# A change to a kernel

A Trainium2 kernel in raw Bass. Each change is traced through the code before it is run; then its result is given, and at the end why.

## The inputs

From the reference program:

~~~python
D_MODEL = 1024
BATCH = 1
SEQ = 256
DEPTH = 2
MOBA_HEADS = 8
HEAD_DIM = D_MODEL // MOBA_HEADS
ROT_DIM = HEAD_DIM // 4
ROPE_THETA = 500000.0
MOBA_BLOCK = 256
MOBA_TOPK = 3
MOBA_Q_CHUNK = 32
DSA_HEADS = 8
DSA_KV_HEADS = 2
DSA_TOPK_MAX = 256
DSA_Q_CHUNK = 128
IDX_HEADS = 8
IDX_DIM = 64
IDX_ROT_DIM = IDX_DIM // 4
D_FF = -(-8 * D_MODEL // (3 * 256)) * 256
MOBA_W = MOBA_HEADS * HEAD_DIM
DSA_QW = DSA_HEADS * HEAD_DIM
DSA_KVW = DSA_KV_HEADS * HEAD_DIM
IDX_QW = IDX_HEADS * IDX_DIM
IN_SIZES = (MOBA_W, MOBA_W, MOBA_W, DSA_QW, DSA_KVW, DSA_KVW, IDX_QW, IDX_DIM, IDX_HEADS, D_MODEL, D_MODEL)
N_IN = 3 * MOBA_W + DSA_QW + 2 * DSA_KVW + IDX_QW + IDX_DIM + IDX_HEADS + 2 * D_MODEL
N_MOD = 6
NORM_EPS = 1e-6
NEG_INF = -1e30
kernel_name = "hybrid_moba_dsa_gated_block"
_drawn_inputs = setup_inputs
def setup_inputs(seed: int = 0) -> dict:
    key = jax.random.key(seed)
    ks = jax.random.split(key, 16)
    f32 = jnp.float32
    x = jax.random.normal(ks[0], (BATCH, SEQ, D_MODEL), f32)
    c = jax.random.normal(ks[1], (BATCH, D_MODEL), f32)
    offset = jax.random.randint(ks[2], (BATCH, 1), 0, 4096, dtype=jnp.int32)
    positions = (offset + jnp.arange(SEQ, dtype=jnp.int32)[None, :]).astype(jnp.int32)
    def nrm(k, shape, fan_in):
        return jax.random.normal(k, shape, f32) * (fan_in ** -0.5)
    def gain(k):
        return 1.0 + 0.05 * jax.random.normal(k, (DEPTH, D_MODEL), f32)
    return {
        "x": x,
        "c": c,
        "positions": positions,
        "w_ada": nrm(ks[3], (DEPTH, D_MODEL, N_MOD * D_MODEL), D_MODEL),
        "b_ada": 0.01 * jax.random.normal(ks[4], (DEPTH, N_MOD * D_MODEL), f32),
        "g_pre_mix": gain(ks[5]),
        "g_post_mix": gain(ks[6]),
        "w_in": nrm(ks[7], (DEPTH, D_MODEL, N_IN), D_MODEL),
        "w_out": nrm(ks[8], (DEPTH, D_MODEL, D_MODEL), D_MODEL),
        "g_pre_ffn": gain(ks[9]),
        "g_post_ffn": gain(ks[10]),
        "w_gate": nrm(ks[11], (DEPTH, D_MODEL, D_FF), D_MODEL),
        "w_up": nrm(ks[12], (DEPTH, D_MODEL, D_FF), D_MODEL),
        "w_down": nrm(ks[13], (DEPTH, D_FF, D_MODEL), D_FF),
    }
def setup_inputs(seed=0):
    import zlib
    import numpy as np
    out = dict(_drawn_inputs(seed))
    spreads = {}
    factors = {}
    for name, (base, spread) in spreads.items():
        noise = np.random.default_rng([zlib.crc32(name.encode()), seed]).standard_normal(out[name].shape)
        drawn = base * np.exp(spread * noise) if base else spread * noise
        out[name] = __import__('jax').numpy.asarray(drawn.astype(out[name].dtype))
    for name, factor in factors.items():
        out[name] = (out[name] * factor).astype(out[name].dtype)
    return out
~~~

## The kernel

This version passes the check below. Parts that the changes do not touch are left out, as marked.

~~~python
from contextlib import ExitStack
import numpy as np
import concourse.bass as bass
from concourse import mybir
P = 128
D = 1024
SEQ = 256
DEPTH = 2
TT = SEQ // P
KT = D // P
DH = 128
HALF = DH // 4 // 2
IH, IDH = 8, 64
IHALF = IDH // 4 // 2
FF = 2816
N_TOP = SEQ // 4
THETA = 500000.0
EPS = 1e-6
NEG = -1e30
TAKEN = -3e38
SCALE = DH ** -0.5
KV_HEADS = 2
UNIT = 2048
SMALL = IDH + IH
HALF_QI = IH * IDH // 2
FIRST_COLS = (SMALL + HALF_QI, HALF_QI)
N_CHUNK = 15
FIRST_HEAD = 3
HEAD_CHUNKS = ([(False, h) for h in range(4)] + [(True, 0), (False, 4), (True, 2), (False, 5)]
               + [(True, 4), (False, 6), (True, 6), (False, 7)])
N_FF = FF // 256
OUT_UNIT = 1 + 2 * (N_CHUNK - 1)
FFN_UNIT = OUT_UNIT + KT // 2
UNITS = FFN_UNIT + 3 * N_FF
RAW, RING = 3, 5
PIECE = 1024
PARTS = 6
ADA_RING = 2
PAIRS = KT // 2
FIRST_ORDER = (("scale", 0), ("unit", 0), ("small", 0), ("shift", 0), ("shift", 1), ("unit", 1),
# ... lines 41 to 43 left out
N_CONST = P + 3 * P + HALF
# ... lines 45 to 47 left out
ALU = mybir.AluOpType
ACT = mybir.ActivationFunctionType
SH1, SC1, GT1, SH2, SC2, GT2 = range(6)
def up_unit(j):
    return FFN_UNIT + (3 * j - 1 if j else 0)
def down_unit(j):
    return FFN_UNIT + (3 * j + 4 if j < N_FF - 1 else 3 * j + 2)
def chunk_units(l, c):
    if c > 1:
        return [2 * c - 1, 2 * c]
    return ([0, 2], [1])[c] if l == 0 else ([0, 1], [2])[c]
def unit_cols(l, u):
    return KT // 2 * FIRST_COLS[0] if u in chunk_units(l, 0) else UNIT
def two_pi_parts():
    rest, parts = 2 * np.pi, []
    for low in (9, 21, 33, 45):
        part = np.floor(rest * 2.0 ** low) / 2.0 ** low
        parts.append(float(part))
        rest -= part
    return parts
RSQRT_BITS = float(0x5F3759DF - 2 ** 22 - 2 ** 31)
NEWTON = 3
ROOT_K = 0.375 ** 0.5
ROUND = 1.5 * 2.0 ** 23
PI_IN = 3.1415925
SPLITS = {2: [u + RING for u in (0, 1, 2)], 3: [u + RING for u in (3, 4)]} \
    | {s: [u + RING for u in chunk_units(0, s - 1)] for s in range(4, N_CHUNK + 1)} \
    | {N_CHUNK + 1: [OUT_UNIT + RING]}
MADE = [p for l in range(DEPTH) for p in (
    (l, GT1), (l, SC2), (l, SH2), (l, GT2), (l + 1, SC1), (l + 1, SH1))][:PARTS * DEPTH - 2]
MIX_PIECES = {1: (2, 0)} | {s: (1, 1) for s in (2, 3, 4)} | {s: (1, 0) for s in (5, 6, 7)} \
    | {s: (1, 1) for s in range(8, 14)} | {14: (1, 0)}
FIRST_PIECES = MIX_PIECES | {1: (0, 0), 9: (2, 1), 13: (2, 1)}
MIX_TABLES = ((8, 12), (5, 11))
def mix_pieces(l, s):
    return (MIX_PIECES if l else FIRST_PIECES).get(s, (0, 0))
TOP_STEPS = range(5, 5 + N_TOP // 16)
def ffn_pieces(l):
    if l + 1 < DEPTH:
        return (0, 2, 3, 3, 3, 3, 3, 3, 2, 2, 0), (4, 8)
    return (1, 1, 1, 1, 1, 1, 1, 1, 0, 0, 0), (9,)
def up_splits(j):
    ahead = [OUT_UNIT + i + RING for i in (1, 2, 3)] if j == 0 else [down_unit(j - 2) + RING] if j > 1 else []
    return ahead, [up_unit(j) + RING, up_unit(j) + 1 + RING]
FIRST_FILL = (4, 5, 8)
FFN_FILL, TURN_FILL = 7, 1
NORMS = [(-1, False, "x", t) for t in range(TT)] + [n for l in range(DEPTH) for n in (
    (l, mid, of, t) for mid in (True, False) for t in range(TT) for of in ("yx" if mid or l + 1 < DEPTH else "y"))]
def squares(n, half=1):
    return n + 1 if n < TT else TT + 2 * (n - TT) + half + 1
def last_norm(n):
    return max((m for m in range(n) if NORMS[m][3] == NORMS[n][3]), default=None)
ATTENDED = [(dsa, h + b) for dsa, h in HEAD_CHUNKS for b in range(1 + dsa)]
HEADS = len(ATTENDED)
def hybrid_decoder_trunk(nc, x_in, c_in, pos_in, const_in, c_row, cols_in, scale_first, shift_first, w_ada, b_ada, gains, w_stream, out):
    with ExitStack() as ctx:
        def sb(name, shape, dt=F32):
            return ctx.enter_context(nc.sbuf_tensor(name, shape, dt))
        def sem(name):
            return ctx.enter_context(nc.semaphore(name))
        ps = ctx.enter_context(nc.psum_tensor("ps", [P, 8, 512], F32))
        QKT, SCO, PTB, OUT = 4, 5, 6, 7
        sb("to_whole_kilobytes", [P, 96])
        minus = sb("minus", [P, P], F32R)
        raw = sb("raw", [P, RAW, UNIT])
        w_hi = sb("w_hi", [P, RING, UNIT], F32R)
# ... lines 114 to 116 left out
        t_hi = sb("t_hi", [P, KT, SEQ], F32R)
# ... lines 118 to 122 left out
        scale_t, shift_t, gate_t, acc = (wide_t[:, i, :] for i in range(4))
        tables = (gate_t, scale_t, shift_t)
        pj = sb("pj", [P, 3, TT, 512])
        hbuf = pj[:, :, :, :].rearrange("p b t n -> p b (t n)")
# ... lines 127 to 153 left out
        cols = sb("cols", [P, 3, KT])
# ... lines 155 to 169 left out
        root = sb("root", [P, TT])
# ... lines 171 to 199 left out
        s_root = sem("root_taken")
# ... lines 201 to 212 left out
        s_act_hi = sem("act_hi_split")
        s_sq = sem("squares_summed")
# ... lines 215 to 227 left out
        s_dve = sem("dve_chain")
# ... lines 229 to 238 left out
        s_y = sem("sublayer_out")
# ... lines 240 to 254 left out
        N_MM, N_ROPE, N_QT, N_TURN, N_SPLIT = 2 * N_CHUNK, N_CHUNK, N_CHUNK - 2, 12 + 2 * N_FF, 12 + 2 * N_FF
# ... lines 256 to 259 left out
        def piece_at(n):
            return ada[:, n % ADA_RING, :], s_ada[n % ADA_RING], 16 * (n // ADA_RING + 1)
        def mm_no(c, t):
            return 2 * t + c + 1 if c < 2 else 2 * c + t + 1
        def turn_no(kind, i):
            return {"h1": -4, "mix": 0, "h2": 4, "m": 8}[kind] + i + 1
        def chunk_bank(l, c, t):
            return SCO if (l, c, t) == (0, 2, 0) else (c % 2) + 2 * t
        def mix_at(m, t, i):
            if i < 2:
                return m[:, i, :, :].rearrange("p k (t n) -> p (k t) n", t=TT)
            return t[:, 4 * (i - 2):4 * (i - 2) + 4, P:2 * P]
        def is_head(c):
            return FIRST_HEAD <= c < N_CHUNK
        def is_pair(c):
            return is_head(c) and HEAD_CHUNKS[c - FIRST_HEAD][0]
        def vhead(c, b=0):
            dsa, h = HEAD_CHUNKS[c - FIRST_HEAD]
            return ATTENDED.index((dsa, h + b))
        def last_head(c):
            return vhead(c, 1 if is_pair(c) else 0)
# ... lines 281 to 283 left out
        N_USED = len(used_units[0])
        def y_no(l, mid, t, half=1):
            return 2 * (4 * l + (0 if mid else 2) + t) + half + 1
        def xup_no(l, mid, t, half=1):
            return 2 * (4 * l + (0 if mid else 2) + t) + half + 1
        def wait_rstd(eng, n):
            eng.wait_ge(s_rstd, n + 1)
        def wait_multiplied(eng, U):
            l, u = U // UNITS, U % UNITS
            if u in used_units[l]:
                eng.wait_ge(s_used, l * N_USED + used_units[l].index(u) + 1)
            elif u < OUT_UNIT:
                c = [chunk_units(l, c)[-1] for c in range(N_CHUNK)].index(u)
                eng.wait_ge(s_mm, l * N_MM + mm_no(c, 1))
            elif u == FFN_UNIT - 1:
                eng.wait_ge(s_y, y_no(l, True, 1))
            elif u == UNITS - 1:
                eng.wait_ge(s_y, y_no(l, False, 1))
            else:
                j = [up_unit(j) + 1 for j in range(N_FF)].index(u)
# ... lines 304 to 306 left out
        def _(sp):
            pieces = [0]
            def load_unit(l, u):
                U = l * UNITS + u
                if U >= DEPTH * UNITS:
                    return
                if U >= RAW:
                    sp.wait_ge(s_lo, U - RAW + 1)
                n = unit_cols(U // UNITS, U % UNITS)
                sp.dma_start(raw[:, U % RAW, 0:n], w_stream[U // UNITS, U % UNITS, :, 0:n]).then_inc(s_raw[U % RAW], 16)
            def load_pieces(count):
                for _ in range(count):
                    n = pieces[0]
                    l, part = MADE[n // KT]
                    dst, landed, _ = piece_at(n)
                    if n >= ADA_RING:
                        sp.wait_ge(s_adause, n - ADA_RING + 1)
                    k = n % KT
                    sp.dma_start(dst, w_ada[l, k * P:(k + 1) * P, part * D:(part + 1) * D]).then_inc(landed, 16)
                    pieces[0] += 1
# ... lines 327 to 375 left out
        def _(pool):
            links = [0]
            def link(ins):
                ins.then_inc(s_pool, 1)
                links[0] += 1
                pool.wait_ge(s_pool, links[0])
            zeroed = [0]
            def seed(buf, l, part, landed):
                nc.gpsimd.memset(buf[:, :], 0.0).then_inc(s_zero, 1)
                zeroed[0] += 1
                pool.wait_ge(s_zero, zeroed[0])
                pool.dma_start(buf[0:1, :], b_ada[l:l + 1, part * D:(part + 1) * D]).then_inc(landed, 16)
            def reduce(n, i):
                pool.wait_ge(s_adause, KT * (n + 1))
                for half in range(2):
                    cols = slice(512 * half, 512 * half + 512)
                    nc.gpsimd.partition_all_reduce(acc[:, cols], tables[i][:, cols], P,
                                                   bass.bass_isa.ReduceOp.add).then_inc(s_reduced, 1)
                    pool.wait_ge(s_reduced, 2 * n + half + 1)
            def finish(n, i, l, which):
                reduce(n, i)
                pool.dma_start(tables[i][:, :], gains[which, l:l + 1, :].broadcast_to([P, D])).then_inc(s_gain, 16)
            def finish_shift(n, done):
                reduce(n, 2)
                nc.gpsimd.tensor_copy(shift_t[:, :], acc[:, :]).then_inc(s_shift, 1)
                pool.wait_ge(s_shift, done)
# ... lines 402 to 464 left out
        def _(act):
            def split_hi(l, u, part=None):
                U = l * UNITS + u
# ... lines 468 to 478 left out
            def copy_chunk(l, c, t):
                act.wait_ge(s_mm, l * N_MM + mm_no(c, t))
                src = ps[:, chunk_bank(l, c, t), :]
                if c < 2 and l:
                    act.wait_ge(s_turn, l * N_TURN + turn_no("h1", 3))
                if c == 0:
                    nc.scalar.activation(kiw[:, t, :], src[:, 0:SMALL], ACT.Copy)
# ... lines 486 to 508 left out
            def softmax_exp(l, v):
                n = l * HEADS + v
                act.wait_ge(s_ttr, n + 1)
                if n:
                    act.wait_ge(s_prT, n)
                if n > 1:
                    act.wait_ge(s_gated, n - 1)
                nc.scalar.activation(prob[:, 0:P], sx[:, 0:P], ACT.Exp, bias=nmax[:, v % 2, 0:1], scale=-1.0,
                                     accum_out=rsum[:, v % 2, 0:1])
                nc.scalar.activation(prob[:, P:3 * P], sx[:, P:3 * P], ACT.Exp, bias=nmax[:, v % 2, 1:2], scale=-1.0,
                                     accum_out=rsum[:, v % 2, 1:2]).then_inc(s_exp, 1)
            def copy_probT(l, v):
                act.wait_ge(s_prT, l * HEADS + v + 1)
                if v:
                    act.wait_ge(s_av, l * HEADS + v)
                else:
                    act.wait_ge(s_iacc, 4 * l + 4)
                nc.scalar.activation(probT, ps[:, PTB, 0:3 * P], ACT.Copy).then_inc(s_pT, 1)
            def copy_qkT(l, c):
                act.wait_ge(s_qT, l * N_QT + c - 1)
                if c == 2:
                    nc.scalar.activation(kbT[:, :], ps[:, QKT, :], ACT.Copy).then_inc(s_qkT, 1)
                    return
                if c > FIRST_HEAD:
                    act.wait_ge(s_sco, l * HEADS + last_head(c - 1) + 1)
                nc.scalar.activation(qkT[:, :], ps[:, QKT, :], ACT.Copy).then_inc(s_qkT, 1)
            def copy_index(l):
                act.wait_ge(s_iT, l * 3 + 1)
                nc.scalar.activation(kiT[:, :], ps[:, OUT, 0:SEQ], ACT.Copy).then_inc(s_iqk, 1)
                for i, bank in enumerate((QKT, PTB)):
                    act.wait_ge(s_iT, l * 3 + 2 + i)
                    nc.scalar.activation(region[:, 512 * i:512 * i + 512], ps[:, bank, :], ACT.Copy).then_inc(s_iqk, 1)
            def rectify(l, i):
                act.wait_ge(s_logit, 4 * l + i + 1)
                if i:
                    act.wait_ge(s_iacc, 4 * l + i)
                for b, bank in enumerate((SCO, OUT)):
                    ins = nc.scalar.activation(relu[:, b, :], ps[:, bank, 0:3 * P], ACT.Relu, scale=float(IDH) ** -0.5)
                ins.then_inc(s_relu, 1)
            def act_hi(l, kind, i, dst, src):
                act.wait_ge(s_turn, l * N_TURN + turn_no(kind, i))
                nc.scalar.activation(dst, src, ACT.Copy).then_inc(s_act_hi, 1)
            def h_hi(l, kind, t):
                for i in range(2):
                    act_hi(l, kind, 2 * t + i, t_hi[:, 4 * i:4 * i + 4, t * P:(t + 1) * P],
                           ps[:, PTB + i, :].rearrange("p (k n) -> p k n", k=4))
            def h_rest(l, kind):
                for i in range(2):
                    act.wait_ge(s_taken, 4 * l + (2 if kind == "h2" else 0) + i - 1)
                    nc.scalar.activation(t_lo[:, 4 * i:4 * i + 4, 0:P], ps[:, PTB + i, :].rearrange("p (k n) -> p k n", k=4),
                                         ACT.Copy).then_inc(s_act_lo, 1)
            def mix_hi(l, i):
                act_hi(l, "mix", i, mix_at(m_hi, t_hi, i), ps[:, QKT, :].rearrange("p (k n) -> p k n", k=4))
            def m_hi_split(l, j, t):
                if j > 1:
                    wait_multiplied(act, l * UNITS + down_unit(j - 2))
                act_hi(l, "m", 2 * j + t, m_hi[:, j % 2, :, t * P:(t + 1) * P],
                       ps[:, PTB + t, 0:256].rearrange("p (k n) -> p k n", k=2))
            def sum_squares(n):
                l, mid, of, t = NORMS[n]
                if l < 0:
                    act.wait_ge(s_x, 16)
                if n > 1:
                    wait_rstd(act, last_norm(n))
                if n:
                    act.wait_ge(s_sq, squares(n - 1))
                if l < 0:
                    nc.scalar.activation(ps[:, 0:2, :].rearrange("p b n -> p (b n)"), x[:, t, :], ACT.Square,
                                         scale=(2.0 * D) ** -0.5, accum_out=ssq[:, t, 0:1]).then_inc(s_sq, 1)
                    return
                for half in range(2):
                    cols = slice(512 * half, 512 * half + 512)
                    if of == "y":
                        act.wait_ge(s_y, y_no(l, mid, t, half))
                    else:
                        act.wait_ge(s_xup, xup_no(l, mid, t, half))
                    nc.scalar.activation(junk[:, cols], ps[:, 2 * t + half, :] if of == "y" else x[:, t, cols], ACT.Square,
                                         scale=float(D) ** -0.5, accum_out=ssq[:, t, half:half + 1]).then_inc(s_sq, 1)
                act.wait_ge(s_sq, squares(n))
                act.wait_ge(s_base, n - TT + 1)
                nc.scalar.activation(root[:, t:t + 1], ssq[:, t, 1:2], ACT.Sqrt, bias=base[:, t:t + 1]).then_inc(s_root, 1)
            def call_root(count):
                if count == 0:
                    act.wait_ge(s_ones, 1)
                else:
                    act.wait_ge(s_called, count)
                nc.scalar.activation(called[:, :], ones[:, 0:1], ACT.Sqrt).then_inc(s_called, 1)
            def border(l, mid):
                to, kind = (l, "h2") if mid else (l + 1, "h1")
                own = [n for n, norm in enumerate(NORMS) if norm[:2] == (l, mid)]
                for n in own:
                    if l >= 0 and NORMS[n][2:] == ("x", 1):
                        h_hi(to, kind, 0)
                        h_rest(to, kind)
                    sum_squares(n)
                if l >= 0 and to < DEPTH:
                    h_hi(to, kind, 1)
            def first_hi(k):
                act.wait_ge(s_first_cols, k + 1)
                if k > 1:
                    act.wait_ge(s_first_lo, k - 1)
                nc.scalar.activation(ffn_m[:, k % 2, :], ps[:, QKT + k % 4, 0:SEQ], ACT.Identity,
                                     bias=first_shift[:, 1, k:k + 1], scale=first_scale[:, k:k + 1]).then_inc(s_first_h, 1)
                act.wait_ge(s_first_h, k + 1)
                nc.scalar.activation(t_hi[:, k, :], ffn_m[:, k % 2, :], ACT.Copy).then_inc(s_first_hi, 1)
            def copy_rows(p):
                act.wait_ge(s_rows, p + 1)
                nc.scalar.activation(scale_rows[p % 2], ps[:, QKT + 2 * p % 4, 2 * P:4 * P], ACT.Copy).then_inc(s_rows_sb, 1)
# ... lines 617 to 622 left out
            wait_rstd(act, 0)
            nc.scalar.activation(hbuf[:, 0, :], x[:, 0, :], ACT.Copy, scale=rstd[:, 0:1]).then_inc(s_xn, 1)
            copy_rows(0)
            act.wait_ge(s_c_wide, 1)
            nc.scalar.activation(c_rows, ps[:, PTB:PTB + 2, :].rearrange("p b n -> p (b n)"), ACT.Silu).then_inc(s_c_rows, 1)
            split_hi(0, 0)
            first_hi(0)
# ... lines 630 to 644 left out
            act.wait_ge(s_ident, 16)
            nc.scalar.activation(minus[:, :], ident, ACT.Copy, scale=-1.0).then_inc(s_minus, 1)
            for l in range(DEPTH):
                copy_chunk(l, 0, 0)
# ... lines 649 to 732 left out
        def _(dve):
            links = [0]
            def link(ins):
                ins.then_inc(s_dve, 1)
                links[0] += 1
                dve.wait_ge(s_dve, links[0])
            def split_lo(l, u, part=None, made=None):
                U = l * UNITS + u
# ... lines 741 to 744 left out
                if part:
                    a = n // 2
                    dve.wait_ge(part, u - RAW + 1)
                    nc.vector.tensor_tensor(w_lo[:, U % RING, 0:a], raw[:, U % RAW, 0:a],
                                            w_hi[:, U % RING, 0:a].bitcast(F32), ALU.subtract).then_inc(made, 1)
                dve.wait_ge(s_hi, U + 1)
                nc.vector.tensor_tensor(w_lo[:, U % RING, a:n], raw[:, U % RAW, a:n],
                                        w_hi[:, U % RING, a:n].bitcast(F32), ALU.subtract).then_inc(s_lo, 1)
            def split_lo_half(l, u, half):
                U = l * UNITS + u
                cols = slice(half * UNIT // 2, (half + 1) * UNIT // 2)
                dve.wait_ge(s_hi, U + 1)
                ins = nc.vector.tensor_tensor(w_lo[:, U % RING, cols], raw[:, U % RAW, cols],
                                              w_hi[:, U % RING, cols].bitcast(F32), ALU.subtract)
                if half:
                    ins.then_inc(s_lo, 1)
# ... lines 761 to 775 left out
            def first_rms():
                tiles = [(rms[:, t, 0:1], rstd[:, t:t + 1], rms[:, t, 1:2], ssq[:, t, 0:1]) for t in range(TT)]
                done = [0, 0]
                def linked(t, ins):
                    ins.then_inc(s_dve, 1)
                    links[0] += 1
                    done[t] = links[0]
                for t, (u, y, e, sq) in enumerate(tiles):
                    linked(t, nc.vector.tensor_scalar(u, sq, EPS / 2, None, ALU.add))
                for t, (u, y, e, sq) in enumerate(tiles):
                    dve.wait_ge(s_dve, done[t])
                    linked(t, nc.vector.tensor_scalar(y.bitcast(I32), u.bitcast(I32), -0.5, RSQRT_BITS, ALU.mult, ALU.add))
                for step in range(NEWTON):
                    for t, (u, y, e, sq) in enumerate(tiles):
                        dve.wait_ge(s_dve, done[t])
                        linked(t, nc.vector.scalar_tensor_tensor(out=e, in0=y, scalar=u, in1=y, op0=ALU.mult, op1=ALU.mult))
                    for t, (u, y, e, sq) in enumerate(tiles):
                        dve.wait_ge(s_dve, done[t])
                        ins = nc.vector.scalar_tensor_tensor(out=y, in0=e, scalar=1.5, in1=y, op0=ALU.subtract, op1=ALU.mult)
                        if step < NEWTON - 1:
# ... lines 796 to 798 left out
            def first_sums(k):
                dve.wait_ge(s_shift_in[k % 4], 16 * (k // 4 + 1))
                if k:
                    dve.wait_ge(s_first_sh, k)
                nc.vector.tensor_tensor_reduce(junk, shift_at[k % 4], c_rows, 1.0, 0.0, ALU.mult, ALU.add,
                                               first_shift[:, 0, k:k + 1]).then_inc(s_first_sh, 1)
            def first_columns(k):
                dve.wait_ge(s_mod, k + 1)
                nc.vector.tensor_scalar(first_scale[:, k:k + 1], ps[:, QKT + k % 4, SEQ:SEQ + 1], cols[:, 1, k:k + 1],
                                        cols[:, 0, k:k + 1], ALU.add, ALU.mult)
                dve.wait_ge(s_first_sh, k + 1)
                nc.vector.tensor_tensor(first_shift[:, 1, k:k + 1], first_shift[:, 0, k:k + 1], cols[:, 2, k:k + 1],
                                        ALU.add).then_inc(s_first_cols, 1)
            def first_lo(k):
                dve.wait_ge(s_first_hi, k + 1)
                nc.vector.tensor_tensor(t_lo[:, k, :], ffn_m[:, k % 2, :], t_hi[:, k, :].bitcast(F32),
                                        ALU.subtract).then_inc(s_first_lo, 1)
            def make_table(n):
                table, extra = ((gate_t, 0.0), (scale_t, 1.0))[(n - 1) % 2]
                dve.wait_ge(s_gain, 16 * n)
                nc.vector.scalar_tensor_tensor(out=table[:, :], in0=acc[:, :], scalar=extra, in1=table[:, :],
                                               op0=ALU.add, op1=ALU.mult).then_inc(s_table, 1)
# ... lines 821 to 863 left out
            def mask_scores(l, v):
                n = l * HEADS + v
                dve.wait_ge(s_sco, n + 1)
                if n:
                    dve.wait_ge(s_exp, n)
                m = keep if ATTENDED[v][0] else causal
                for t, cols in enumerate((slice(0, P), slice(P, 3 * P))):
                    ins = nc.vector.tensor_tensor_reduce(sx[:, cols], ps[:, SCO, cols], m[:, cols], -SCALE, 3e38,
                                                         ALU.add, ALU.min, nmax[:, v % 2, t:t + 1])
                ins.then_inc(s_ttr, 1)
# ... lines 874 to 907 left out
            def take_top(last):
                for t, cols in enumerate((slice(0, P), slice(P, 3 * P))):
                    ins = nc.vector.max(max8[:, t, :], score[:, cols])
                link(ins)
                for t, cols in enumerate((slice(0, P), slice(P, 3 * P))):
                    ins = nc.vector.match_replace(score[:, cols], max8[:, t, :], score[:, cols], TAKEN)
                link(ins)
                if last:
                    link(nc.vector.tensor_scalar(keep[:, :], score[:, :], 0.5 * TAKEN, NEG, ALU.is_gt, ALU.mult))
                    link(nc.vector.tensor_tensor(keep[:, :], keep[:, :], causal, ALU.add))
            def act_lo(l, kind, i, dst, src, hi):
                dve.wait_ge(s_act_hi, l * N_SPLIT + turn_no(kind, i))
                nc.vector.tensor_tensor(dst, src, hi.bitcast(F32), ALU.subtract).then_inc(s_act_lo, 1)
            def h_lo(l, kind):
                t = 1
                for i in range(2):
                    at = (slice(None), slice(4 * i, 4 * i + 4), slice(t * P, (t + 1) * P))
                    act_lo(l, kind, 2 * t + i, t_lo[at], ps[:, PTB + i, :].rearrange("p (k n) -> p k n", k=4), t_hi[at])
            def mix_lo(l, i):
                act_lo(l, "mix", i, mix_at(m_lo, t_lo, i), ps[:, QKT, :].rearrange("p (k n) -> p k n", k=4),
                       mix_at(m_hi, t_hi, i))
            def m_lo_split(l, j, t):
                at = (slice(None), j % 2, slice(None), slice(t * P, (t + 1) * P))
                act_lo(l, "m", 2 * j + t, m_lo[at], ps[:, PTB + t, 0:256].rearrange("p (k n) -> p k n", k=2), m_hi[at])
            def scaled(l, mid, t):
                dve.wait_ge(s_xup, xup_no(l, mid, t))
                for half in range(2):
                    cols = slice(512 * half, 512 * half + 512)
                    nc.vector.tensor_tensor(hbuf[:, t, cols], x[:, t, cols], scale_t[:, cols], ALU.mult).then_inc(s_dve, 1)
                    links[0] += 1
                    if half == 0:
                        first_half(NORMS.index((l, mid, "x", t)))
                made[t] = links[0]
            def normed(l, mid, t):
                inverse_root(NORMS.index((l, mid, "x", t)))
                wait_rstd(dve, NORMS.index((l, mid, "x", t)))
                dve.wait_ge(s_dve, made[t])
                for i in range(2):
                    cols = slice(512 * i, 512 * i + 512)
                    shift = shift_t[:, cols]
                    nc.vector.scalar_tensor_tensor(out=hbuf[:, t, cols], in0=hbuf[:, t, cols],
                                                   scalar=rstd[:, t:t + 1], in1=shift,
                                                   op0=ALU.mult, op1=ALU.add).then_inc(s_h, 1)
                    if i == 0 and t == 0:
                        first_half(NORMS.index((l, mid, "y", 1)))
            def first_half(n):
                t = NORMS[n][3]
                dve.wait_ge(s_sq, squares(n, 0))
                nc.vector.tensor_scalar(base[:, t:t + 1], ssq[:, t, 0:1], EPS, None, ALU.add).then_inc(s_base, 1)
            def negated_squares(n):
                t = NORMS[n][3]
                dve.wait_ge(s_sq, squares(n))
                dve.wait_ge(s_base, n - TT + 1)
                nc.vector.tensor_scalar(rms[:, t, 0:1], ssq[:, t, 1:2], base[:, t:t + 1], -ROOT_K, ALU.add,
                                        ALU.mult).then_inc(s_dve, 1)
                links[0] += 1
            def inverse_root(n):
                t = NORMS[n][3]
                negated_squares(n)
                dve.wait_ge(s_root, n - TT + 1)
                nc.vector.reciprocal(rstd[:, t:t + 1], root[:, t:t + 1]).then_inc(s_dve, 1)
                links[0] += 1
                dve.wait_ge(s_dve, links[0])
                corrected(t)
            def corrected(t):
                u, e, y = rms[:, t, 0:1], rms[:, t, 1:2], rstd[:, t:t + 1]
                link(nc.vector.scalar_tensor_tensor(out=e, in0=y, scalar=u, in1=y, op0=ALU.mult, op1=ALU.mult))
                link(nc.vector.scalar_tensor_tensor(out=e, in0=e, scalar=1.25 / ROOT_K, in1=e, op0=ALU.add, op1=ALU.mult))
                nc.vector.scalar_tensor_tensor(out=y, in0=e, scalar=1.875, in1=y, op0=ALU.add, op1=ALU.mult).then_inc(s_rstd, 1)
            def gated(l, mid, t):
                n = NORMS.index((l, mid, "y", t))
                if t == 0 or l + 1 == DEPTH and not mid:
                    first_half(n)
                y = rstd[:, t:t + 1]
                ready = t == 1 and (mid or l + 1 < DEPTH)
                if ready:
                    negated_squares(n)
                    summed = links[0]
                for half in range(2):
                    cols = slice(512 * half, 512 * half + 512)
                    dve.wait_ge(s_sq, squares(n, half))
                    nc.vector.tensor_tensor(hbuf[:, t, cols], ps[:, 2 * t + half, :], gate_t[:, cols],
                                            ALU.mult).then_inc(s_dve, 1)
                    links[0] += 1
                    if half == 0:
                        if not ready:
                            negated_squares(n)
                            summed = links[0]
                        else:
                            dve.wait_ge(s_root, n - TT + 1)
                            nc.vector.reciprocal(y, root[:, t:t + 1]).then_inc(s_dve, 1)
                            links[0] += 1
                            summed = links[0]
                made[t] = links[0]
                if not ready:
                    dve.wait_ge(s_root, n - TT + 1)
                    nc.vector.reciprocal(y, root[:, t:t + 1]).then_inc(s_dve, 1)
                    links[0] += 1
                    summed = links[0]
                dve.wait_ge(s_dve, summed)
                corrected(t)
            def added(l, mid, t):
                wait_rstd(dve, NORMS.index((l, mid, "y", t)))
                dve.wait_ge(s_dve, made[t])
                if not mid and l + 1 == DEPTH:
                    for i in range(2):
                        cols = slice(512 * i, 512 * i + 512)
                        nc.vector.scalar_tensor_tensor(out=x[:, t, cols], in0=hbuf[:, t, cols], scalar=rstd[:, t:t + 1],
                                                       in1=x[:, t, cols], op0=ALU.mult, op1=ALU.add).then_inc(s_final, 1)
                    return
                for i in range(2):
                    cols = slice(512 * i, 512 * i + 512)
                    nc.vector.scalar_tensor_tensor(out=x[:, t, cols], in0=hbuf[:, t, cols], scalar=rstd[:, t:t + 1],
                                                   in1=x[:, t, cols], op0=ALU.mult, op1=ALU.add).then_inc(s_xup, 1)
            made = [0, 0]
            def border(l, mid):
                to, kind = (l, "h2") if mid else (l + 1, "h1")
# ... lines 1025 to 1045 left out
            nc.vector.tensor_tensor_reduce(junk, x[:, 1, :], x[:, 1, :], 0.5 / D, 0.0, ALU.mult, ALU.add,
                                           ssq[:, 1, 0:1]).then_inc(s_sq, 1)
            dve.wait_ge(s_sq, TT)
            first_rms()
            wait_rstd(dve, 1)
            nc.vector.tensor_scalar(hbuf[:, 1, :], x[:, 1, :], rstd[:, 1:2], None, ALU.mult).then_inc(s_xn, 1)
            dve.wait_ge(s_cols, 16)
            link(nc.vector.tensor_scalar(cols[:, 1, :], cols[:, 1, :], 1.0, None, ALU.add))
# ... lines 1054 to 1084 left out
            for l in range(DEPTH):
# ... lines 1086 to 1135 left out
                for j in range(N_FF):
# ... lines 1137 to 1143 left out
                    for t in range(TT):
# ... lines 1145 to 1150 left out
                        if j:
                            dve.wait_ge(s_turn, l * N_TURN + turn_no("m", 2 * (j - 1) + t))
                        nc.vector.tensor_tensor(ffn_m[:, t, :], ffn_s[:, t, :], ps[:, QKT + t, 256:512],
                                                ALU.mult).then_inc(s_m, 1)
# ... lines 1155 to 1168 left out
                border(l, False)
        @block.tensor
        def _(pe):
            def product(dst, hi, lo, w_h, w_l, first, last):
                nc.tensor.matmul(dst, hi, w_h, start=first, stop=False)
                nc.tensor.matmul(dst, hi, w_l, start=False, stop=False)
                return nc.tensor.matmul(dst, lo, w_h, start=False, stop=last)
            def hi_then_lo(l, kind, t, dst, cols, unit):
                for part in ("hi", "lo"):
                    for k in range(KT):
                        U, a = l * UNITS + unit(k), (k % 4) * cols
                        if k % 4 == 0:
                            if part == "hi":
                                pe.wait_ge(s_act_hi, l * N_SPLIT + turn_no(kind, 2 * t + k // 4))
                                if t == 0:
                                    pe.wait_ge(s_lo, U + 1)
                            else:
                                pe.wait_ge(s_act_lo, l * N_SPLIT + turn_no(kind, 2 * t + k // 4))
                        w_h, w_l = w_hi[:, U % RING, a:a + cols], w_lo[:, U % RING, a:a + cols]
                        if part == "hi":
                            if t == 0 and k in (0, 4):
                                pe.wait_ge(s_minus, 1)
                                nc.tensor.matmul(ps[:, PTB + k // 4, :], minus[:, :], t_hi[:, k:k + 4, 0:P],
                                                 start=False, stop=True, skip_group_check=True).then_inc(s_taken, 1)
                            nc.tensor.matmul(dst, t_hi[:, k, t * P:(t + 1) * P], w_h, start=k == 0, stop=False)
                            nc.tensor.matmul(dst, t_hi[:, k, t * P:(t + 1) * P], w_l, start=False, stop=False)
                        else:
                            ins = nc.tensor.matmul(dst, t_lo[:, k, t * P:(t + 1) * P], w_h, start=False, stop=k == KT - 1)
                            if t == 1 and k == 3:
                                ins.then_inc(s_used, 1)
                return ins
            def project(l, c, t, between=None):
                units = chunk_units(l, c)
                cols = FIRST_COLS[c] if c < 2 else 512
                bank = chunk_bank(l, c, t)
# ... lines 1204 to 1213 left out
                for k in range(KT):
                    U = l * UNITS + units[k // per]
# ... lines 1216 to 1225 left out
            def down(l, u, t, hi, lo, first, last, between=None):
                U = l * UNITS + u
                pe.wait_ge(s_lo, U + 1)
                for n in range(2):
# ... lines 1230 to 1234 left out
                    if last:
                        ins.then_inc(s_y, 1)
                    if between and n == 0:
                        between()
                if not last and t == 1:
                    ins.then_inc(s_used, 1)
            def turn(dst, blocks, signal):
                for i, blk in enumerate(blocks):
                    ins = nc.tensor.transpose(dst[:, i * P:(i + 1) * P], blk, ident)
                ins.then_inc(signal, 1)
            def turn_h(l, kind, t):
                for i in range(2):
                    pe.wait_ge(s_h, 8 * l - (4 if kind == "h1" else 0) + 2 * t + i + 1)
                    if t:
                        pe.wait_ge(s_act_lo, l * N_SPLIT + turn_no(kind, i))
                    for k in range(4):
                        ins = nc.tensor.matmul(ps[:, PTB + i, k * P:(k + 1) * P], hbuf[:, t, (4 * i + k) * P:(4 * i + k + 1) * P],
                                               ident, start=k == 0, stop=k == 3, is_transpose=True)
                    ins.then_inc(s_turn, 1)
            def turn_index(l):
                pe.wait_ge(s_roped, l * N_ROPE + 2)
                turn(ps[:, OUT, :], [kid[:, t, :, :].rearrange("p a n -> p (a n)") for t in range(TT)], s_iT)
                for i, bank in enumerate((QKT, PTB)):
                    turn(ps[:, bank, :], [pj[:, 1, t, (2 * i + j) * P:(2 * i + j + 1) * P]
                                          for j in range(2) for t in range(TT)], s_iT)
            def turn_qk(l, c):
                pe.wait_ge(s_roped, l * N_ROPE + c + 1)
                if c == 2:
                    pe.wait_ge(s_iqk, 3 * l + 2)
                else:
                    pe.wait_ge(s_qkT, l * N_QT + c - 2)
                step = 2 if is_pair(c) else 1
                turn(ps[:, QKT, :], [pj[:, c % 3, t, step * j * P:(step * j + 1) * P]
                                     for j in range(2) for t in range(TT)], s_qT)
# ... lines 1269 to 1281 left out
            def scores(l, c, b):
# ... lines 1283 to 1293 left out
                nc.tensor.matmul(ps[:, SCO, 0:P], q[:, 0:P], k[:, 0:P], start=True, stop=True)
                nc.tensor.matmul(ps[:, SCO, P:3 * P], q[:, P:SEQ], k, start=True, stop=True).then_inc(s_sco, 1)
            def turn_prob(l, v):
                n = l * HEADS + v
                pe.wait_ge(s_exp, n + 1)
                if v:
                    pe.wait_ge(s_pT, n)
                else:
                    pe.wait_ge(s_iqk, 3 * l + 3)
                turn(ps[:, PTB, :], [prob[:, i * P:(i + 1) * P] for i in range(3)], s_prT)
# ... lines 1304 to 1316 left out
            def fill(bank, stationary, moving, cols, count, at=0):
                for _ in range(count):
                    nc.tensor.matmul(ps[:, bank, at:at + cols], stationary, moving, start=True, stop=True)
            def keep_on(bank, count):
                fill(bank, ones[:, :], ones[:, :], P, count, 2 * P)
            def partial_rows(p):
                bank = QKT + 2 * p % 4
                pe.wait_ge(s_scale_in[p % 2], 16 * (p // 2 + 1))
                if p > 1:
                    pe.wait_ge(s_first_h, 2 * p - 3)
                for k in range(KT):
                    j = 32 * (k % 4)
                    ins = nc.tensor.matmul(ps[j:j + 32, bank, 2 * P:4 * P], cs_wide[:, k, :],
                                           scale_at[p % 2][:, k * 2 * P:(k + 1) * 2 * P], start=k < 4, stop=k > 3)
                ins.then_inc(s_rows, 1)
            def scale_columns(p):
                pe.wait_ge(s_rows_sb, p + 1)
                for i in range(2):
                    if p > 1:
                        pe.wait_ge(s_first_h, 2 * p + i - 3)
                    k = 2 * p + i
                    nc.tensor.matmul(ps[:, QKT + k % 4, 2 * P:3 * P], scale_rows[p % 2][:, i * P:(i + 1) * P],
                                     pick[:, :].broadcast_to([P, P]), start=True, stop=True)
                    turn(ps[:, QKT + k % 4, :], [hbuf[:, t, k * P:(k + 1) * P] for t in range(TT)], s_mod)
# ... lines 1341 to 1354 left out
            def first_products(k, chunks):
                for t in range(TT):
                    for c in chunks:
                        first_product(c, t, k)
# ... lines 1359 to 1410 left out
            def turn_mixed(l, i):
                pe.wait_ge(s_gated, l * HEADS + 1 + max(v for v, (_, h) in enumerate(ATTENDED) if h // 2 == i))
                if i < 2:
                    pe.wait_ge(s_qkT, l * N_QT + N_QT - 1 + i)
                if i:
                    pe.wait_ge(s_act_lo, l * N_SPLIT + turn_no("mix", i - 1))
                turn(ps[:, QKT, :],
                     [mixed[:, t, (2 * i + k) * P:(2 * i + k + 1) * P] for k in range(2) for t in range(TT)], s_turn)
            def out_unit(l, i, t, between=None):
                pe.wait_ge(s_act_lo, l * N_SPLIT + turn_no("mix", i))
                if i == 0:
                    pe.wait_ge(s_pj, l * N_MM + mm_no(N_CHUNK - 1, t))
                down(l, OUT_UNIT + i, t, mix_at(m_hi, t_hi, i), mix_at(m_lo, t_lo, i), i == 0, i == KT // 2 - 1, between)
            def up(l, j, t, between=None):
# ... lines 1425 to 1431 left out
                for k in range(KT):
                    U = l * UNITS + up_unit(j) + k // 4
# ... lines 1434 to 1441 left out
            def turn_m(l, j, t):
                pe.wait_ge(s_m, 2 * (l * N_FF + j) + t + 1)
                pe.wait_ge(s_act_lo, l * N_SPLIT + (turn_no("m", 2 * (j - 1) + t) if j else turn_no("h2", 2 + t)))
                turn(ps[:, PTB + t, :], [ffn_m[:, t, k * P:(k + 1) * P] for k in range(2)], s_turn)
            def down_chunk(l, j, t):
                pe.wait_ge(s_act_lo, l * N_SPLIT + turn_no("m", 2 * j + t))
                if j == 0:
                    pe.wait_ge(s_xup, xup_no(l, True, t))
                down(l, down_unit(j), t, mix_at(m_hi, t_hi, j % 2), mix_at(m_lo, t_lo, j % 2), j == 0, j == N_FF - 1)
# ... lines 1451 to 1531 left out
_INS = ("x_in", "c_in", "pos_in", "const_in", "c_row", "cols_in", "scale_first", "shift_first", "w_ada", "b_ada", "gains", "w_stream")
# ... lines 1533 to 1545 left out
        def put(u, rows):
            k = rows.shape[0] // P
            flat = rows.reshape(k, P, -1).transpose(1, 0, 2).reshape(P, -1)
            stream[l, u, :, :flat.shape[1]] = flat
# ... lines 1550 to 1585 left out
def kernel(**inputs):
    import concourse.bacc as bacc
    from concourse.bass_utils import run_bass_kernel_spmd
    nc = bacc.Bacc("TRN2", target_bir_lowering=False, num_devices=1)
    arrays = {k: np.ascontiguousarray(v) for k, v in laid_out(**inputs).items()}
    args = [nc.dram_tensor(n, arrays[n].shape, mybir.dt.from_np(arrays[n].dtype), kind="ExternalInput").ap() for n in _INS]
    out = nc.dram_tensor("out", (TT, P, D), F32, kind="ExternalOutput").ap()
    hybrid_decoder_trunk(nc, *args, out)
    r = run_bass_kernel_spmd(nc, [arrays], core_ids=[0])
    return r.results[0]["out"].reshape(1, SEQ, D)
~~~

## The check

Each version is built for the chip and then run in the instruction-level simulator with its race detector on. The run must end, and the outputs must be finite and agree with the reference within bounds. A version can fail by a data race, a semaphore race, a deadlock, NaN or inf, wrong values, a read of memory that it has not written, or a refusal by the build. The simulator fills memory that was never written with NaN and refuses most reads of bytes that still belong to an earlier tile.

## Change 1, to the kernel above

~~~diff
--- before.py
+++ after.py
@@ -548,8 +548,8 @@
             def act_hi(l, kind, i, dst, src):
                 act.wait_ge(s_turn, l * N_TURN + turn_no(kind, i))
                 nc.scalar.activation(dst, src, ACT.Copy).then_inc(s_act_hi, 1)
-            def h_hi(l, kind, t):
-                for i in range(2):
+            def h_hi(l, kind, t, halves=(0, 1)):
+                for i in halves:
                     act_hi(l, kind, 2 * t + i, t_hi[:, 4 * i:4 * i + 4, t * P:(t + 1) * P],
                            ps[:, PTB + i, :].rearrange("p (k n) -> p k n", k=4))
             def h_rest(l, kind):
@@ -584,9 +584,14 @@
                         act.wait_ge(s_xup, xup_no(l, mid, t, half))
                     nc.scalar.activation(junk[:, cols], ps[:, 2 * t + half, :] if of == "y" else x[:, t, cols], ACT.Square,
                                          scale=float(D) ** -0.5, accum_out=ssq[:, t, half:half + 1]).then_inc(s_sq, 1)
+                turned = mid and of == "y" and t == 1
+                if turned:
+                    h_hi(l, "h2", 0, (0,))
                 act.wait_ge(s_sq, squares(n))
                 act.wait_ge(s_base, n - TT + 1)
                 nc.scalar.activation(root[:, t:t + 1], ssq[:, t, 1:2], ACT.Sqrt, bias=base[:, t:t + 1]).then_inc(s_root, 1)
+                if turned:
+                    h_hi(l, "h2", 0, (1,))
             def call_root(count):
                 if count == 0:
                     act.wait_ge(s_ones, 1)
@@ -598,7 +603,8 @@
                 own = [n for n, norm in enumerate(NORMS) if norm[:2] == (l, mid)]
                 for n in own:
                     if l >= 0 and NORMS[n][2:] == ("x", 1):
-                        h_hi(to, kind, 0)
+                        if not mid:
+                            h_hi(to, kind, 0)
                         h_rest(to, kind)
                     sum_squares(n)
                 if l >= 0 and to < DEPTH:
@@ -948,8 +954,8 @@
                     nc.vector.scalar_tensor_tensor(out=hbuf[:, t, cols], in0=hbuf[:, t, cols],
                                                    scalar=rstd[:, t:t + 1], in1=shift,
                                                    op0=ALU.mult, op1=ALU.add).then_inc(s_h, 1)
-                    if i == 0 and t == 0:
-                        first_half(NORMS.index((l, mid, "y", 1)))
+                if t == 0:
+                    first_half(NORMS.index((l, mid, "y", 1)))
             def first_half(n):
                 t = NORMS[n][3]
                 dve.wait_ge(s_sq, squares(n, 0))
@@ -974,32 +980,32 @@
                 link(nc.vector.scalar_tensor_tensor(out=e, in0=y, scalar=u, in1=y, op0=ALU.mult, op1=ALU.mult))
                 link(nc.vector.scalar_tensor_tensor(out=e, in0=e, scalar=1.25 / ROOT_K, in1=e, op0=ALU.add, op1=ALU.mult))
                 nc.vector.scalar_tensor_tensor(out=y, in0=e, scalar=1.875, in1=y, op0=ALU.add, op1=ALU.mult).then_inc(s_rstd, 1)
+            def gate_half(l, t, half):
+                cols = slice(512 * half, 512 * half + 512)
+                nc.vector.tensor_tensor(hbuf[:, t, cols], ps[:, 2 * t + half, :], gate_t[:, cols],
+                                        ALU.mult).then_inc(s_dve, 1)
+                links[0] += 1
+                made[t] = links[0]
             def gated(l, mid, t):
                 n = NORMS.index((l, mid, "y", t))
                 if t == 0 or l + 1 == DEPTH and not mid:
                     first_half(n)
                 y = rstd[:, t:t + 1]
-                ready = t == 1 and (mid or l + 1 < DEPTH)
-                if ready:
+                early = t == 1 and not mid and l + 1 < DEPTH
+                if early:
                     negated_squares(n)
+                dve.wait_ge(s_sq, squares(n, 0))
+                gate_half(l, t, 0)
+                if early:
+                    dve.wait_ge(s_root, n - TT + 1)
+                    nc.vector.reciprocal(y, root[:, t:t + 1]).then_inc(s_dve, 1)
+                    links[0] += 1
                     summed = links[0]
-                for half in range(2):
-                    cols = slice(512 * half, 512 * half + 512)
-                    dve.wait_ge(s_sq, squares(n, half))
-                    nc.vector.tensor_tensor(hbuf[:, t, cols], ps[:, 2 * t + half, :], gate_t[:, cols],
-                                            ALU.mult).then_inc(s_dve, 1)
-                    links[0] += 1
-                    if half == 0:
-                        if not ready:
-                            negated_squares(n)
-                            summed = links[0]
-                        else:
-                            dve.wait_ge(s_root, n - TT + 1)
-                            nc.vector.reciprocal(y, root[:, t:t + 1]).then_inc(s_dve, 1)
-                            links[0] += 1
-                            summed = links[0]
-                made[t] = links[0]
-                if not ready:
+                else:
+                    negated_squares(n)
+                dve.wait_ge(s_sq, squares(n, 1))
+                gate_half(l, t, 1)
+                if not early:
                     dve.wait_ge(s_root, n - TT + 1)
                     nc.vector.reciprocal(y, root[:, t:t + 1]).then_inc(s_dve, 1)
                     links[0] += 1
@@ -1186,9 +1192,11 @@
                                 pe.wait_ge(s_act_lo, l * N_SPLIT + turn_no(kind, 2 * t + k // 4))
                         w_h, w_l = w_hi[:, U % RING, a:a + cols], w_lo[:, U % RING, a:a + cols]
                         if part == "hi":
-                            if t == 0 and k in (0, 4):
+                            if t == 0 and k < 2:
                                 pe.wait_ge(s_minus, 1)
-                                nc.tensor.matmul(ps[:, PTB + k // 4, :], minus[:, :], t_hi[:, k:k + 4, 0:P],
+                                if k:
+                                    pe.wait_ge(s_act_hi, l * N_SPLIT + turn_no(kind, 1))
+                                nc.tensor.matmul(ps[:, PTB + k, :], minus[:, :], t_hi[:, 4 * k:4 * k + 4, 0:P],
                                                  start=False, stop=True, skip_group_check=True).then_inc(s_taken, 1)
                             nc.tensor.matmul(dst, t_hi[:, k, t * P:(t + 1) * P], w_h, start=k == 0, stop=False)
                             nc.tensor.matmul(dst, t_hi[:, k, t * P:(t + 1) * P], w_l, start=False, stop=False)
~~~

### Trace

1. Hunks in order.
 - `h_hi` gains `halves=(0, 1)`. It touches PSUM banks 6 and 7, `t_hi[:, :, 0:P]`, `s_turn` and `s_act_hi`.
 - ACT `sum_squares`: for `mid`, `"y"`, t = 1, half 0 of `h_hi(l, "h2", 0)` goes before the wait for `s_base` and the Sqrt, and half 1 after it.
 - ACT `border`: the whole `h_hi(to, kind, 0)` stays only for `not mid`.
 - DVE `normed`: `first_half` of y, t = 1 moves behind both `s_h` increments.
 - DVE `gated`: rewritten with `gate_half`; the old `ready` becomes `early`, which no longer includes mid.
 - PE `hi_then_lo`: the second `minus` matmul moves from k = 4 to k = 1, with an added `s_act_hi` wait.

2. Are the halves run once each? For (l, True), `NORMS` gives y0, x0, y1, x1. At y1 `turned` is true, so half 0 then half 1 are issued. At x1 only `h_rest` remains, since `h_hi` is under `if not mid`. For (0, False), `turned` is false and both halves run at x1 as before. For l < 0, `sum_squares` returns earlier. `s_act_hi` still rises 5 then 6 within the layer for h2 (`turn_no` gives 4 + i + 1), after mix 1 to 4. Counts are unchanged.

3. Can ACT block forever at the new half 0, inside y1 and before its Sqrt?
 - It waits for `s_turn` ≥ 5 (l = 0). `turn_h` raises this after `s_h` ≥ 8l + 1 = 1.
 - `normed(l, True, 0)` raises `s_h` after rstd of x0, which needs the Sqrt of x0. ACT issued that one NORMS entry earlier.
 - In the old `normed`, `first_half` sat between the two `s_h` increments and waited for `s_sq` of y1 half 0. Now both `s_h` increments come with no wait on y1.
 - ACT has also already issued both y1 squares before it waits for the turn, so `first_half` gets its `s_sq`.
 The cycle does not close on these lines.

4. Then ACT waits for `s_base` of y1. With n = 4 in layer 0 (two initial norms, y0 = 2, x0 = 3, y1 = 4), the value is n - TT + 1 = 3. The increments are y0 in `gated`, x0 in `scaled`, y1 in `normed(0)`: the third. DVE's `border` calls are left out, but `normed(0)` must precede `gated(1)`: the old `gated(1)` already reached `negated_squares`, which waits for that third increment, and the only call that makes it for mid is in `normed` with t = 0. So DVE issues it before its own wait for `s_root`. ACT's Sqrt follows, `gated(1)` goes on, and half 1 then waits for `s_turn` 6, fed by `s_h` 2, already raised.

5. Could PE stand in the way of the turn? The PE program's main sequence is left out. `s_y` of y1 comes from `down` with `last`; `between` runs after n == 0. If the turn were in there, `s_h` would still come without y1, and the second half of `s_y` would follow. A PE wait before the turn that depends on y1's Sqrt is not printed, so none is assumed.

6. Is `t_hi[:, 0:4, 0:P]` overwritten while still read? `mix_at` for i = 2, 3 uses `t_hi[..., P:2 * P]`, the other token half, so the out projection does not collide. The earlier PE readers of columns 0:P are matmuls issued before the turn; the Trainium skill says matmuls complete in program order, and the increment rides on the last transpose matmul. The same `s_turn` wait guards the write.

7. PSUM banks of the earlier copies. Half 0 reads bank 6 after turn 5, while PE may be transposing into bank 7: different banks. Half 1 reads bank 7 after turn 6. In the meantime PE, released by `s_act_hi` 5, may write bank 6 by the k = 0 `minus` matmul; ACT's read of bank 6 has completed by then, since the increment is on that activation. ACT's squares of y1 read banks 2 and 3, and DVE's gate reads those too. No pairing here shares a bank.

8. PE at k = 1: `ps[:, PTB + k, :]` is bank 7, and `t_hi[:, 4 * k:4 * k + 4, 0:P]` is rows 4 to 7, 4 × 128 = 512 columns, exactly one bank. That is the operand the old k = 4 used. At k = 0, bank 6 with rows 0 to 3. The added wait `turn_no(kind, 1)` covers the copy into rows 4 to 7 and the read of bank 7. The k = 4 wait by `k % 4 == 0` stays for its weights. For h1 both copies are issued back to back before `h_rest`, so the k = 1 wait is met as well.

9. Does `start=False` still accumulate on the transposed data? `turn_h` starts bank 7 with `start=k == 0`, then writes the other columns; these are fp32 transposes, and the Trainium skill says an fp32 transpose sets the written bits. The `minus` matmul therefore adds. `dst` is another accumulation group; interrupting it at k = 1 is no different in kind from k = 4, provided its bank differs: `project` uses `chunk_bank`, 0 or 2 for chunk 0, and the printed multiply reads `up` results from QKT + t, banks 4 and 5. A clear by `start` reaches only its own bank. `project` and `up` are partly hidden.

10. `s_taken`: h2 of layer 0 gives 1, 2; h1 of layer 1 gives 3, 4; h2 gives 5, 6. `h_rest` waits for 4l + 2 + i - 1, so 1, 2; then 3, 4; then 5, 6. These match. It is issued at x1, after half 1 has released k = 1, so PE can reach both. `t_lo[:, :, 0:P]` is not the mix half either.

11. What did the old, later `s_act_hi` 5 imply that is lost? It followed y1's Sqrt. After it PE writes bank 6, then the up banks; the mix copies from QKT come earlier on ACT, and `out_unit` waits for `s_act_lo` of the mix. `down_chunk` writes banks 0 to 3 only after `s_xup`. Nothing printed relies on the Sqrt.

12. DVE `gated`, mid, t = 1: wait squares half 0, `gate_half` 0, `negated_squares` (waits full squares and base), wait half 1, `gate_half` 1, wait `s_root`, reciprocal, `summed`, wait, `corrected`. Bank 2 is read by DVE while ACT squares bank 3; bank 3 only after `squares(n, 1)`. `summed` is after rms and reciprocal, so both are visible to `corrected`. Early (layer 0, not mid, t = 1): negated 1, gate 2, reciprocal 3 = `summed`, gate 4 = `made`; `added` waits for `made`. Other cases take the late path, where `summed` is assigned too. In the last layer, not mid, t = 1 calls `first_half` in `gated`, as before.

13. Reuse of small tiles: `root[:, 1]` is rewritten after `wait_rstd(last_norm(n))`; `rms[:, 1]` readers finish through `link` or `s_rstd`; `base[:, 1]` is rewritten for x1 in `scaled`, which waits for `s_xup` after the y1 norm ended. Closed.

14. Forecast: no fault found. The riskiest change is ACT waiting for PE's turn before y1's Sqrt; it is closed by `normed` giving the first `s_h` with no wait on y1, and by ACT issuing both y1 squares before it waits for the turn. The riskiest new access is the k = 1 `minus` write into bank 7, closed by the added `s_act_hi` wait. The remaining doubt is the hidden PE order. The version should pass.

Verdict before the run: it passes the check (chance of passing: 86 in 100).

### Result

The version passed the check. It also gave the right result on a Trainium2 chip.

## Why change 1 passed

A near version failed with a data race:

~~~text
PsumBankConflict: PSUM bank conflict (core 0): Activation READ(ps) and the earlier DVE READ(ps) both use PSUM bank 1, partitions 0-31, and nothing orders them: the earlier instruction is DVE instruction #446 and engine Activation is only synchronized with DVE instructions through #442.
Prior Instruction I-2915 : DVE TensorTensor wait:S[sublayer_out]>=2 out=[dt.float32@pj_set+512:[[3072, 128], [1, 512]]] in=[dt.float32@ps_set+512:[[4096, 128], [1, 512]], dt.float32@wide_t_set+2560:[[4096, 128], [1, 512]]] op=AluOpType.mult  update:S[dve_chain]++1
[cut]
~~~

From that version to this one:

~~~diff
--- before.py
+++ after.py
@@ -91,5 +91,5 @@
     return ahead, [up_unit(j) + RING, up_unit(j) + 1 + RING]
 FIRST_FILL = (4, 5, 8)
-FFN_FILL, TURN_FILL = 5, 1
+FFN_FILL, TURN_FILL = 7, 1
 NORMS = [(-1, False, "x", t) for t in range(TT)] + [n for l in range(DEPTH) for n in (
     (l, mid, of, t) for mid in (True, False) for t in range(TT) for of in ("yx" if mid or l + 1 < DEPTH else "y"))]
@@ -992,20 +992,19 @@
                     first_half(n)
                 y = rstd[:, t:t + 1]
-                if t == 1 and not mid and l + 1 < DEPTH:
+                early = t == 1 and not mid and l + 1 < DEPTH
+                if early:
                     negated_squares(n)
-                    dve.wait_ge(s_sq, squares(n, 0))
-                    gate_half(l, t, 0)
+                dve.wait_ge(s_sq, squares(n, 0))
+                gate_half(l, t, 0)
+                if early:
                     dve.wait_ge(s_root, n - TT + 1)
                     nc.vector.reciprocal(y, root[:, t:t + 1]).then_inc(s_dve, 1)
                     links[0] += 1
                     summed = links[0]
-                    dve.wait_ge(s_y, y_no(l, mid, t, 1))
-                    gate_half(l, t, 1)
                 else:
-                    dve.wait_ge(s_sq, squares(n, 0))
-                    gate_half(l, t, 0)
-                    dve.wait_ge(s_y, y_no(l, mid, t, 1))
-                    gate_half(l, t, 1)
                     negated_squares(n)
+                dve.wait_ge(s_sq, squares(n, 1))
+                gate_half(l, t, 1)
+                if not early:
                     dve.wait_ge(s_root, n - TT + 1)
                     nc.vector.reciprocal(y, root[:, t:t + 1]).then_inc(s_dve, 1)
~~~

The easiest place to break is the rewritten `gated`. ACT squares `ps[:, 2 * t + half, :]` after `act.wait_ge(s_y, y_no(l, mid, t, half))`, and `gate_half` reads the same bank on DVE. `dve.wait_ge(s_sq, squares(n, 1))` before `gate_half(l, t, 1)` makes DVE wait for the square of that half, whose activation carries the `s_sq` increment. Half 0 has `squares(n, 0)`. `negated_squares(n)`, which on both paths now comes before `gate_half(l, t, 1)`, waits for the same count as `squares(n, 1)`.

The near version had `dve.wait_ge(s_y, y_no(l, mid, t, 1))` there. On the late path, where `negated_squares(n)` came only afterwards, both engines were then released by the same matmul and nothing ordered them. The message fits: `wait:S[sublayer_out]>=2` is `y_no(0, True, 0, 1)` = 2, and bank 1 is 2·0 + 1, so DVE #446 is the second `gate_half` of layer 0, mid, t = 0. The ACT read is likely the square of that half; the message does not print that instruction. The rule comes from the message, and the Trainium skill's PSUM page agrees: ScalarE and VectorE reads of one bank and quadrant collide even when both only read.

The earlier turn on ACT does not close a cycle, because half 0 needs only the first `s_h`, which `normed` raises with no wait on y1, and ACT has issued both y1 squares before it waits for the turn, so `first_half` gets its `s_sq`. The `minus` matmul at k = 1 has its own `s_act_hi` wait.

The trace in hindsight. The forecast was right. Step 12 decided it: "bank 3 only after `squares(n, 1)`" is the order that the near version lacked. It spelled out t = 1, while the message shows t = 0, which takes the same late path. Steps 3 and 4 close the other risk: `turn_no("h2", 0)` = 5, and the `s_base` wait for n = 4 is 3. The last sentence of step 7, "No pairing here shares a bank", is false: ACT's squares of y1 and DVE's gate share banks 2 and 3, as the sentence before it says, and only the `s_sq` order of step 12 keeps them apart. The formula in step 10 is the one for h2; for h1 `h_rest` has 0 in place of the 2, which gives the 3, 4 that the step lists. Steps 4, 5, 6 and 9 rested in part on left-out lines: DVE's `border` calls, PE's main order, the earlier readers of `t_hi`, and the `dst` banks. The pass settles that this order does not deadlock and that the k = 1 accumulation gives right values in the simulator; the chip run gave the right result too.

To carry over. When a change reorders reads of a PSUM bank that two engines both read, check that the later engine waits for the other reader's completion and not merely for the matmul that filled the bank.
